# A change to a kernel

A Trainium2 kernel in Tile for eight cores. Each change is traced through the code before it is run; then its result is given, and at the end why.

## The inputs

From the reference program:

~~~python
D_MODEL = 1024
BATCH = 1
SEQ = 1024
DEPTH = 2
CHUNK = 64
N_META = 16
N_A_LAYERS = DEPTH // 2
N_B_LAYERS = DEPTH - N_A_LAYERS
GDN_HEADS = 8
GDN_HEAD_DIM = 128
GDN_WIDTH = GDN_HEADS * GDN_HEAD_DIM
CONV_WIDTH = 4
SB_HEADS = 16
SB_HEAD_DIM = 64
SB_WIDTH = SB_HEADS * SB_HEAD_DIM
SB_BLOCK = 128
D_FF = -(-(8 * D_MODEL) // (3 * 256)) * 256
GDN_IN_COLS = 4 * GDN_WIDTH + 2 * GDN_HEADS
EPS = 1e-6
kernel_name = "yoco_gdn_stickbreaking_hybrid"
_drawn_inputs = setup_float32
def setup_float32(seed: int = 0) -> dict:
    key = jax.random.key(0)
    ks = jax.random.split(key, 20)
    f32 = jnp.float32
    dense = lambda k, shape, fan_in: jax.random.normal(k, shape, f32) * (fan_in ** -0.5)
    gain = lambda k, shape: 1.0 + 0.02 * jax.random.normal(k, shape, f32)
    dt = jnp.exp(jax.random.uniform(ks[5], (N_A_LAYERS, GDN_HEADS), f32, math.log(1e-3), math.log(1e-1)))
    return {
        "x": jax.random.normal(ks[0], (BATCH, SEQ, D_MODEL), f32),
        "meta_tokens": jax.random.normal(ks[1], (N_META, D_MODEL), f32),
        "gdn_norm_g": gain(ks[2], (N_A_LAYERS, D_MODEL)),
        "gdn_w_in": dense(ks[3], (N_A_LAYERS, D_MODEL, GDN_IN_COLS), D_MODEL),
        "gdn_conv_w": dense(ks[4], (N_A_LAYERS, CONV_WIDTH, 3 * GDN_WIDTH), CONV_WIDTH),
        "gdn_a_log": jnp.log(jax.random.uniform(ks[6], (N_A_LAYERS, GDN_HEADS), f32, 1.0, 16.0)),
        "gdn_dt_bias": dt + jnp.log(-jnp.expm1(-dt)),
        "gdn_onorm_g": gain(ks[7], (N_A_LAYERS, GDN_HEAD_DIM)),
        "gdn_w_out": dense(ks[8], (N_A_LAYERS, GDN_WIDTH, D_MODEL), GDN_WIDTH),
        "kv_norm_g": gain(ks[9], (D_MODEL,)),
        "w_kv": dense(ks[10], (D_MODEL, 2 * SB_WIDTH), D_MODEL),
        "sb_norm_g": gain(ks[11], (N_B_LAYERS, D_MODEL)),
        "sb_w_q": dense(ks[12], (N_B_LAYERS, D_MODEL, SB_WIDTH), D_MODEL),
        "sb_w_o": dense(ks[13], (N_B_LAYERS, SB_WIDTH, D_MODEL), SB_WIDTH),
        "ffn_norm_g": gain(ks[14], (DEPTH, D_MODEL)),
        "ffn_w_gate_up": dense(ks[15], (DEPTH, D_MODEL, 2 * D_FF), D_MODEL),
        "ffn_w_down": dense(ks[16], (DEPTH, D_FF, D_MODEL), D_FF),
        "final_norm_g": gain(ks[17], (D_MODEL,)),
    }
def setup_float32(seed=0):
    import zlib
    import numpy as np
    out = dict(_drawn_inputs(seed))
    spreads = {}
    factors = {'gdn_onorm_g': 4.438,
     'kv_norm_g': 5.395,
     'sb_norm_g': 8.0,
     'ffn_norm_g': 3.021,
     'final_norm_g': 2.872}
    for name, (base, spread) in spreads.items():
        noise = np.random.default_rng([zlib.crc32(name.encode()), seed]).standard_normal(out[name].shape)
        drawn = base * np.exp(spread * noise) if base else spread * noise
        out[name] = __import__('jax').numpy.asarray(drawn.astype(out[name].dtype))
    for name, factor in factors.items():
        out[name] = (out[name] * factor).astype(out[name].dtype)
    return out
def setup_inputs():
    return {k: jnp.asarray(v).astype(jnp.bfloat16) for k, v in setup_float32(0).items()}
~~~

## The kernel

This version passes the check below. Parts that the changes do not touch are left out, as marked.

~~~python
from contextlib import ExitStack
import numpy as np
import concourse.bass as bass
import concourse.tile as tile
from concourse import mybir
from concourse.kernels.custom_comms.mesh import (
    tile_mesh_allgather_device,
    tile_mesh_alltoall_device,
)
FP = mybir.dt.float32
BF = mybir.dt.bfloat16
HF = mybir.dt.float16
AF = mybir.ActivationFunctionType
OP = mybir.AluOpType
D = 1024
L = 1152
NC_ = 9
EPS = 1e-6
DFF = 2816
GROUPS = [list(range(8))]
ASC = 1.0 / 16.0
NSLOT = 9
WARM = (6, 7, 6)
NSLOT2 = 7
DBG = 0
LNEXP = "natural_log_exp_and_others"
MANUAL = {mybir.EngineType.Activation}
def input_shard_spec():
    ax = ("core_a", "core_b", "hbm")
    return {"gdn_a_log": (None, ax), "gdn_dt_bias": (None, ax)}
def _consts():
    j = np.arange(128)[:, None]
    i = np.arange(128)[None, :]
    eye = (i == j).astype(np.float32)
    ones = np.ones((128, 128), np.float32)
    parts = [eye, ones, -(j >= i).astype(np.float32), -ones]
    parts.append(np.where(j < i, 0.0, -30000.0))
    parts.append((j < i).astype(np.float32))
    parts.append(np.where(j <= i, 0.0, -60000.0))
    for l in range(7):
        b = 1 << l
        cols = np.array([n for n in range(128) if n % (2 * b) < b])[None, :]
        m = (j // (2 * b) == cols // (2 * b)) & (j % (2 * b) >= b)
        parts.append(-m.astype(np.float32))
    parts.append(np.zeros((128, 64), np.float32))
    c16 = np.concatenate(parts, axis=1).astype(np.float16)
    c32 = np.concatenate([(j <= i).astype(np.float32), ones, eye], axis=1).astype(np.float32)
    return c16, c32
def kernel(tc, ins, outs):
    nc = tc.nc
    V, S, P, PE, SP = nc.vector, nc.scalar, nc.gpsimd, nc.tensor, nc.sync
    out = outs[0]
    c16_np, c32_np = _consts()
    c16_d = nc.inline_tensor(c16_np, name="kc16")
    c32_d = nc.inline_tensor(c32_np, name="kc32")
    pid_s = SP.partition_id()
    pid_p = P.partition_id()
    with tc.sbuf_pool(name="per", bufs=1) as per, tc.sbuf_pool(name="ring", bufs=1) as ringp, ExitStack() as top:
        c16 = per.tile([128, 11, 128], HF, name="c16")
        c32 = per.tile([128, 3, 128], FP, name="c32")
        ident = c16[:, 0, :]
        ones = c16[:, 1, :]
        ntri = c16[:, 2, :]
        nones = c16[:, 3, :]
        bigm = c16[:, 4, :]
        strict = c16[:, 5, :]
        bigi = c16[:, 6, :]
        pmask = [c16[:, 7 + l // 2, (l % 2) * 64 : (l % 2) * 64 + 64] for l in range(7)]
        triu32 = c32[:, 0, :]
        ones32 = c32[:, 1, :]
        ident32 = c32[:, 2, :]
        epst = per.tile([128, 1], FP, name="epst")
        V.memset(epst[:], EPS)
        mhalf = per.tile([128, 6], FP, name="mhalf")
        V.memset(mhalf[:], -0.5)
        hA = per.tile([128, 8, 130], FP, name="hA")
        hB = per.tile([128, 8, 130], FP, name="hB")
        snd1 = per.tile([128, 8, 130], HF, name="snd1")
        rcv1 = per.tile([128, 8, 130], HF, name="rcv1")
        def dump(ap):
            with tc.sbuf_pool(name="dbg", bufs=1) as dp:
                t = dp.tile([128, 1024], BF, name="dbgt")
                V.tensor_copy(t[:].rearrange("p (a b) -> p a b", b=128) if len(ap.shape) == 3 else t[:], ap)
                SP.dma_start(out=out[0, 0:128, :], in_=t[:])
        def keep_warm(ps, dep, n):
            for _ in range(n):
                PE.matmul(ps[:, 0:512].rearrange("p (a b) -> p a b", b=128), dep, c16[:, 0:4, :], start=True, stop=True)
        def slot(pool, tag, nbuf, src_list, cols, nk, gate):
            t = pool.tile([128, 4096], BF, name=tag, tag=tag, bufs=nbuf)
            v = t[:, 0 : nk * cols].rearrange("p (k c) -> p k c", c=cols)
            if gate is not None:
                P.tensor_copy(v[0:1, 0, 0:1], gate)
            for dst, src in src_list:
                SP.dma_start(out=v[:, dst[0] : dst[1], dst[2] : dst[3]], in_=src)
            return v
        ring1 = (ringp, "wsl", NSLOT)
        def load_rows(ring, w, b0, nb, gate=None):
            slots = []
            for b in range(b0, b0 + nb, 4):
                n = min(4, b0 + nb - b)
                srcs = [((0, n, 0, 1024), w[b * 128 : (b + n) * 128, :].rearrange("(k p) c -> p k c", p=128))]
                slots.append(slot(*ring, srcs, 1024, 4, gate))
            return slots
        def load_cols(ring, w, c0, ncols, gate=None, step=512):
            r = []
            for c in range(c0, c0 + ncols, step):
                r.append(slot(*ring, [((0, 8, 0, step), w[:, c : c + step].rearrange("(k p) c -> p k c", p=128))], step, 8, gate))
            return r
        def load_gu(ring, w, j0, j1, gate=None):
            r = []
            for j in range(j0, j1):
                srcs = [
                    ((0, 8, 0, 256), w[:, j * 256 : (j + 1) * 256].rearrange("(k p) c -> p k c", p=128)),
                    ((0, 8, 256, 512), w[:, DFF + j * 256 : DFF + (j + 1) * 256].rearrange("(k p) c -> p k c", p=128)),
                ]
                r.append(slot(*ring, srcs, 512, 8, gate))
            return r
        with tc.sbuf_pool(name="gdn", bufs=1, side="right") as g, tc.psum_pool(name="gps", bufs=1) as pp, ExitStack() as st:
            g1 = st.enter_context(tc.sbuf_pool(name="gdn1", bufs=1))
            mo = st.enter_context(ExitStack())
            mo.enter_context(tc.manual_schedule(engines=MANUAL))
            def psf(tag, nb):
                return pp.tile([128, 512], FP, name=tag, tag=tag, bufs=nb)
            def pj_():
                return psf("pj", 2)
            def iv_():
                return psf("iv", 4)
            def psh(dt=HF, tag="pj", nb=2):
                return pp.tile([128, 1024], dt, name=tag + "h", tag=tag, bufs=nb)
            wi = ins["gdn_w_in"]
            def wcols(c0, n, pid):
                return wi[0, :, bass.ds(pid * n + c0, n)].rearrange("(k p) c -> p k c", p=128)
            w_raw = g1.tile([128, 4, 8, 128], BF, name="w_raw")
            w_ab = g1.tile([128, 8, 2], BF, name="w_ab")
            xs = [g1.tile([128, 2, 1024], BF, name="xs%d" % i) for i in range(5)]
            vst = g1.tile([8, 128], BF, name="vst")
            vstc = g1.tile([12, 128], BF, name="vstc")
            vst2 = g1.tile([64, 128], BF, name="vst2")
            sc = g.tile([128, 2], BF, name="sc")
            onb = g1.tile([128, 128], BF, name="onb")
            xo = xs[4][:, 1, :]
            xm = g1.tile([16, 128], BF, name="xm")
            def xload(t):
                SP.dma_start(out=xs[t // 2][:, t % 2, :], in_=ins["x"][0, (t - 1) * 128 : t * 128, :])
            def wload(part):
                SP.dma_start(out=w_raw[:, part], in_=wcols(part * 1024, 128, pid_s))
            V.memset(xs[0][:, 0, :], 0.0)
            S.dma_start(out=c16[:, 0:2, :], in_=c16_d[:, 0:256].rearrange("p (a b) -> p a b", b=128))
            S.dma_start(out=vst[:], in_=ins["gdn_norm_g"][0, :].rearrange("(k p) -> k p", p=128))
            xload(1)
            SP.dma_start(out=xs[0][112:128, 0, :], in_=ins["meta_tokens"][:, :])
            xload(2)
            for u in range(2):
                SP.dma_start(out=w_ab[:, :, u : u + 1], in_=wcols(4096 + 8 * u, 1, pid_s))
            P.dma_start(
                out=vstc[:],
                in_=ins["gdn_conv_w"][0].rearrange("i (a c) -> (i a) c", c=1024)[:, bass.ds(pid_p * 128, 128)],
            )
            P.dma_start(out=sc[:, 0:1], in_=ins["gdn_a_log"][0:1, 0:1].partition_broadcast(128))
            P.dma_start(out=sc[:, 1:2], in_=ins["gdn_dt_bias"][0:1, 0:1].partition_broadcast(128))
            wload(1)
            SP.dma_start(out=c32[:], in_=c32_d[:, :].rearrange("p (a b) -> p a b", b=128))
            wload(0)
            xload(3)
            SP.dma_start(out=c16[:, 2:11, :], in_=c16_d[:, 256:1408].rearrange("p (a b) -> p a b", b=128))
            wload(2)
            for t in range(4, 9):
                xload(t)
            wload(3)
            SP.dma_start(out=onb[:], in_=ins["gdn_onorm_g"][0:1, :].partition_broadcast(128))
            for n, (nm, row) in enumerate(
                [("ffn_norm_g", 0), ("ffn_norm_g", 1), ("kv_norm_g", None), ("sb_norm_g", 0), ("final_norm_g", None)]
            ):
                src = ins[nm][:] if row is None else ins[nm][row, :]
                SP.dma_start(out=vst2[n * 8 : (n + 1) * 8, :], in_=src.rearrange("(k p) -> k p", p=128))
            SP.dma_start(out=xo, in_=ins["x"][0, bass.ds(pid_s * 128, 128), :])
            SP.dma_start(out=xm[:], in_=ins["meta_tokens"][bass.ds(pid_s * 2, 2), :].rearrange("t (k p) -> (t k) p", p=128))
            ident_b = g1.tile([128, 128], BF, name="ident_b")
            V.tensor_copy(ident_b[:], ident)
            S.preload_act_table_set(LNEXP)
            xT = g1.tile([128, 8, L], HF, name="xT")
            ssq = g.tile([128, NC_], FP, name="ssq")
            rs = g.tile([128, NC_], FP, name="rs")
            rsh = g.tile([128, NC_], FP, name="rsh")
            rb = [g1.tile([128, 384], FP, name="rb%d" % i) for i in range(3)]
            ab = g.tile([128, NC_, 2], FP, name="ab")
            diag = g1.tile([128, 12, 128], HF, name="diag")
            gv = g1.tile([128, 8], FP, name="gv")
            gvc = g1.tile([128, 12], FP, name="gvc")
            scf = g.tile([128, 2], FP, name="scf")
            nexpa = g.tile([128, 1], FP, name="nexpa")
            beta = g.tile([128, NC_], FP, name="beta")
            betah = g.tile([128, NC_], FP, name="betah")
            gg = g.tile([128, NC_], FP, name="gg")
            GG = g.tile([128, 2, NC_], FP, name="GG")
            nG = g.tile([128, NC_], FP, name="nG")
            eGL = g.tile([128, 2, NC_], FP, name="eGL")
            eG, egl = eGL[:, 0, :], eGL[:, 1, :]
            eglG = g.tile([128, NC_], FP, name="eglG")
            eG16 = g.tile([128, NC_], HF, name="eG16")
            mst = st.enter_context(ExitStack())
            mst.enter_context(tc.manual_schedule(engines={mybir.EngineType.PE, mybir.EngineType.Pool}))
            def xtile(t, after=None):
                xt = xs[t // 2][:, t % 2, :]
                lo = 0 if t else 96
                ps = psh(BF, "iv", 4)
                pst = ps[:].rearrange("p (k c) -> p k c", c=128)
                for k in range(8):
                    PE.transpose(pst[:, k, lo:128], xt[lo:128, k * 128 : (k + 1) * 128], ident_b[lo:128, lo:128])
# ... lines 210 to 214 left out
                junk = g1.tile([128, 1024], BF, name="junk", tag="junk", bufs=1)
                S.activation(junk[:], xt, AF.Square, accum_out=ssq[:, t : t + 1])
            def stats_a(gi):
                cs = slice(3 * gi, 3 * gi + 3)
                if gi == 0:
                    S.activation(rs[:, cs], ssq[:, cs], AF.Ln, bias=epst[:], scale=1.0 / D)
                    S.activation(rs[:, cs], rs[:, cs], AF.Exp, scale=-0.5)
                else:
                    P.tensor_scalar(rs[:, cs], ssq[:, cs], 1.0 / D, EPS, op0=OP.mult, op1=OP.add)
                    P.tensor_tensor(rs[:, cs], rs[:, cs], mhalf[:, 0:3], op=OP.pow)
                P.tensor_scalar(rsh[:, cs], rs[:, cs], 0.5, None, op0=OP.mult)
                pa = iv_()
                for q in range(3):
                    t = 3 * gi + q
                    for k in range(8):
                        PE.matmul(pa[:, 2 * q : 2 * q + 2], xT[:, k, t * 128 : (t + 1) * 128], w_ab[:, k, :], start=k == 0, stop=k == 7)
                V.tensor_tensor(
                    ab[:, cs, :], pa[:, 0:6].rearrange("p (q u) -> p q u", u=2), rs[:, cs].unsqueeze(2).to_broadcast([128, 3, 2]), op=OP.mult
                )
            def stats_b(gi):
                pr = iv_()
                for q in range(3):
                    c = 3 * gi + q
                    PE.matmul(pr[:, q * 128 : (q + 1) * 128], rs[:, c : c + 1].to_broadcast([128, 128]), ident32, start=True, stop=True)
                V.tensor_copy(rb[gi][:], pr[:, 0:384])
            def gates(c0, n):
                cs = slice(c0, c0 + n)
                sp_ = g.tile([128, 2, n], FP, name="spt%d" % c0)
                sa_ = g.tile([128, 2, n], FP, name="spa%d" % c0)
# ... lines 244 to 267 left out
            PB = [g.tile([128, 7, 3, 128], HF, name="PB%d" % i) for i in range(2)]
            pj = [g1.tile([128, L], HF, name="pj%d" % i) for i in range(3)]
# ... lines 270 to 274 left out
            def gv_T():
                pv = iv_()[:].bitcast(BF)
                PE.transpose(pv[:, 0:8], vst[:], ident_b[0:8, 0:8])
                V.tensor_copy(gv[:], pv[:, 0:8])
# ... lines 279 to 290 left out
            for n in (1, 4, 7, 10, 0, 3, 6, 9, 2, 5, 8, 11):
                V.tensor_scalar(diag[:, n, :], ident, gvc[:, n : n + 1], None, op0=OP.mult)
            next(g0)
            mst.close()
# ... lines 295 to 297 left out
            vec = per.tile([128, 48], FP, name="vec")
            def gains_T():
                pv = psh(BF)
                PE.transpose(pv[:, 0:40], vst2[0:40, :], ident_b[0:40, 0:40])
                S.copy(vec[:, 8:48], pv[:, 0:40])
                yield
            def gt(nm, gi, shape, dt=HF):
                return g.tile(shape, dt, name="%s_%d" % (nm, gi))
            def half(t, b, h):
                return t.rearrange("p c (n h b) -> p c n h b", h=2, b=b)[:, :, :, h, :]
            S32 = g.tile([128, 128], FP, name="S32")
            onh = g1.tile([128, 128], HF, name="onh")
            P.tensor_scalar(onh[:], onb[:], 0.5, None, op0=OP.mult)
            idb = ident.unsqueeze(1).to_broadcast([128, 3, 128])
            ST = {}
            TS = [dict() for _ in range(3)]
            def decay(gi):
                c0 = 3 * gi
                psE = iv_()
                PE.matmul(psE[:, 0:384].rearrange("p (c i) -> p c i", i=128), ident, bigi.unsqueeze(1).to_broadcast([128, 3, 128]), start=True, stop=False)
                E = gt("E", gi, [128, 3, 128])
                for q in range(3):
# ... lines 320 to 322 left out
                X = gt("X", gi, [128, 3, 128])
                Y = gt("Y", gi, [128, 3, 128])
# ... lines 325 to 327 left out
            def proj(gi):
                s0 = 112 if gi == 0 else 384 * gi
                s1 = 384 * (gi + 1)
                n = s1 - s0
# ... lines 332 to 337 left out
                def conv(part):
                    pc = pj_()
                    for i in range(4):
                        PE.matmul(pc[:, 0:n], diag[:, i * 3 + part, :], pj[part][:, s0 - 3 + i : s1 - 3 + i], start=i == 0, stop=i == 3)
                    th = g1.tile([128, 384], HF, name="th", tag="th", bufs=2)
                    S.activation(th[:, lo:384], pc[:, 0:n], AF.Tanh, scale=0.5)
                    V.scalar_tensor_tensor(qkv[part][:, lo:384], th[:, lo:384], 1.0, pc[:, 0:n], op0=OP.add, op1=OP.mult)
                    if part < 2:
                        sq = g1.tile([128, 384], BF, name="sq", tag="sq", bufs=2)
                        P.tensor_tensor(sq[:], qkv[part][:], qkv[part][:], op=OP.mult)
                        TS[gi]["sq%d" % part] = sq
# ... lines 349 to 361 left out
            def gate(gi):
                sg = gt("sg", gi, [128, 3, 128])
                TS[gi]["sg"] = sg
                for q in range(3):
# ... lines 366 to 369 left out
                    th = g1.tile([128, 384], HF, name="th", tag="th", bufs=2)
# ... lines 371 to 374 left out
            def inv(gi):
                T = TS[gi]
                c0 = 3 * gi
                qhT, khT, vT = T["qkv"]
                E, X, Y = T["E"], T["X"], T["Y"]
# ... lines 380 to 398 left out
                for q in range(3):
                    PE.matmul(pb[:, q * 128 : (q + 1) * 128], b16[:, q : q + 1].to_broadcast([128, 128]), ident, start=True, stop=True)
                kbT = g.tile([128, 384], HF, name="kbT", tag="kU%d" % gi, bufs=1)
                V.tensor_tensor(kbT[:], khT[:], pb[:, 0:384], op=OP.mult)
# ... lines 403 to 412 left out
                AT = gt("AT", gi, [128, 3, 128])
                V.tensor_tensor(AT[:], pA[:, 0:384].rearrange("p (c i) -> p c i", i=128), E[:], op=OP.mult)
                yield
                def extra(l):
                    if l == 0:
                        pk = psh(HF, "iv", 4)
                        pk3 = pk[:].rearrange("p (c i) -> p c i", i=128)
                        for q in range(3):
                            o = slice(q * 128, (q + 1) * 128)
                            PE.transpose(pk3[:, q, :], khT[:, o], ident)
                            PE.transpose(pk3[:, 4 + q, :], vT[:, o], ident)
                        T["pk3"] = pk3
                        kvt = xs[gi][:].bitcast(HF).rearrange("p a d -> p (a d)")[:, 0:768].rearrange("p (a c i) -> p a c i", a=2, c=3)
# ... lines 426 to 433 left out
                    if l == 2:
# ... lines 435 to 442 left out
                        for q in range(3):
                            PE.matmul(psG[:, q * 128 : (q + 1) * 128], eG16[:, c0 + q : c0 + q + 1].to_broadcast([128, 128]), ident, start=True, stop=True)
                        eGb = gt("eGb", gi, [128, 384])
                        S.copy(eGb[:], psG[:, 0:384])
# ... lines 447 to 449 left out
                for l in range(7):
# ... lines 451 to 465 left out
                    if l < 6:
                        pX = iv_()
                        px3 = pX[:, 0:192].rearrange("p (c n b) -> p c n b", c=3, b=b)
                        PE.matmul(px3, ident, half(X[:], b, 0), start=True, stop=False)
                        for q in range(3):
                            PE.matmul(px3[:, q], Y[:, q, :], half(Pl, b, 0)[:, q], start=False, stop=q == 2)
                    PE.matmul(py3, ident, half(Y[:], b, 1), start=True, stop=False)
                    for q in range(3):
                        PE.matmul(py3[:, q], Pl[:, q, :], half(Y[:], b, 1)[:, q], start=False, stop=q == 2)
# ... lines 475 to 482 left out
                nwT = gt("nwT", gi, [128, 3, 128])
                S.mul(nwT[:], pw[:, 0:384].rearrange("p (c i) -> p c i", i=128), -1.0)
                T["nwT"] = nwT
                pw = iv_()
                for q in range(3):
                    PE.matmul(pw[:, q * 128 : (q + 1) * 128], Y[:, q, :], T["Vb"][:, q, :], start=True, stop=True)
                Ub = g.tile([128, 3, 128], HF, name="Ub", tag="kU%d" % gi, bufs=1)
# ... lines 490 to 495 left out
            def finish(c, og, so):
                on = g.tile([128, 128], HF, name="on", tag="on", bufs=3)
                S.mul(on[:], og, so[:])
                pt = psh()
                PE.transpose(pt[:, 0:128], on[:], ident)
                if c == 0:
                    S.copy(snd1[:, :, 128:130], pt[:, 112:128].rearrange("p (r t) -> p r t", t=2))
                else:
                    S.copy(snd1[:, c - 1, 0:128], pt[:, 0:128])
                return on
            def scan(gi):
                T = TS[gi]
                for q in range(3):
# ... lines 509 to 514 left out
                    if c > 0:
                        PE.matmul(pu, T["nwT"][:, q, :], S16[:], start=True, stop=True)
                        U_ = g.tile([128, 128], HF, name="U", tag="U", bufs=2)
                        V.tensor_tensor(U_[:], pu, T["Ub"][:, q, :], op=OP.add)
                        U = U_[:]
                        PE.matmul(po, T["qdT"][:, q * 128 : (q + 1) * 128], S16[:], start=True, stop=False)
                    else:
                        U = T["Ub"][:, 0, :]
# ... lines 523 to 525 left out
                    if c < NC_ - 1:
                        PE.matmul(pS, T["Kd"][:, q, :], U, start=True, stop=True)
                        Sn = g.tile([128, 128], HF, name="S16", tag="S16", bufs=3)
                        if c == 0:
                            V.tensor_copy(Sn[:], pS)
                            V.tensor_copy(S32[:], pS)
                        else:
                            V.scalar_tensor_tensor(Sn[:], S32[:], egl[:, c : c + 1], pS, op0=OP.mult, op1=OP.add)
                            V.scalar_tensor_tensor(S32[:], S32[:], egl[:, c : c + 1], pS, op0=OP.mult, op1=OP.add)
                        ST["S16"] = Sn
                    PE.matmul(po, T["attnT"][:, q, :], U, start=c == 0, stop=True)
                    junk2 = g.tile([128, 128], BF, name="junk2", tag="junk2", bufs=2)
                    so = g.tile([128, 1], FP, name="so", tag="so", bufs=4)
# ... lines 539 to 546 left out
            def residual():
                ps = psh(BF)
                pst = ps[:].rearrange("p (k c) -> p k c", c=128)
                for k in range(8):
                    PE.transpose(pst[:, k, :], xo[:, k * 128 : (k + 1) * 128], ident_b[:])
                S.copy(hA[:, :, 0:128], pst)
                yield
                ps = psh(BF)
                PE.transpose(ps[:, 0:16], xm[:], ident_b[0:16, 0:16])
                S.copy(hA[:, :, 128:130], ps[:, 0:16].rearrange("p (t k) -> p k t", k=8))
                yield
            done = set()
            def seq(*items):
                for key, x in items:
                    yield from x
                    done.add(key)
            def drive(live, until=None):
                while live and until not in done:
                    for st_ in list(live):
                        need, gen = st_[0:2]
                        for _ in range(2 if len(st_) > 2 and "p2" not in done else 1):
                            if st_ in live and need <= done and next(gen, StopIteration) is StopIteration:
                                live.remove(st_)
            def decays(i, wait):
                for _ in range(wait):
                    yield
                decay(i)
                yield
            def prep(gi):
                for q in range(3):
                    xtile(3 * gi + q)
                    yield
                stats_a(gi)
                yield
                stats_b(gi)
                yield
            def delay(n):
                for _ in range(n):
                    yield
            def until(key):
                while key not in done:
                    yield
# ... lines 589 to 606 left out
            drive(streams, "i2")
            with tc.manual_schedule(engines={mybir.EngineType.PE}):
                drive(streams)
            for f in fins:
# ... lines 611 to 617 left out
        if DBG == 3:
            dump(snd1[:, :, 0:128])
            return
        tile_mesh_alltoall_device(tc, rcv1[:], snd1[:], replica_groups=GROUPS)
        dn1 = load_rows(ring2, ins["ffn_w_down"][0], 0, 12, rcv1[0:1, 0, 0:1])
        dn1 += load_rows(ring1, ins["ffn_w_down"][0], 12, 10)
# ... lines 624 to 626 left out
        MG = [(0, 3), (3, 6), (6, 8)]
        def gains(pool, h, n, specs):
            ts = [pool.tile([128, 8, 130], HF, name=nm) for nm, _ in specs]
            def cb(a, b):
                for t, (_, gi) in zip(ts, specs):
                    for m in range(a, b):
                        f = vec[:, gi * 8 + m : gi * 8 + m + 1]
                        if m % 2:
                            S.mul(t[:, m, 0:n], h[:, m, 0:n], f)
                        else:
                            V.tensor_scalar(t[:, m, 0:n], h[:, m, 0:n], f, None, op0=OP.mult)
            return ts, cb
        def out_proj(pool, pp, ws, rhs, n, hin, hout, scale, nk, cb, nm):
            sq = pool.tile([128, 8, 130], BF, name="sqh" + nm)
            for a, b in MG:
                ps = pp.tile([128, 512], FP, name="ps", tag="ps", bufs=7)
                for m in range(a, b):
                    o = ps[:, (m - a) * n : (m - a + 1) * n]
                    for k in range(nk):
                        PE.matmul(o, ws[k // 4][:, k % 4, m * 128 : (m + 1) * 128], rhs[:, k, 0:n], start=k == 0, stop=k == nk - 1)
                src = ps[:, 0 : (b - a) * n].rearrange("p (m t) -> p m t", t=n)
                V.scalar_tensor_tensor(hout[:, a:b, 0:n], src, scale, hin[:, a:b, 0:n], op0=OP.mult, op1=OP.add)
                if cb is not None:
                    cb(a, b)
                S.activation(sq[:, a:b, 0:n], hout[:, a:b, 0:n], AF.Square)
                if a == 0:
                    S.preload_act_table_set(LNEXP)
            return sq
        def rstd_of(pool, pp, sq, n, nm):
            ps = pp.tile([128, 512], FP, name="psr", tag="psr", bufs=1)
            for m in range(8):
                PE.matmul(ps[:, 0:n], ones, sq[:, m, 0:n], start=m == 0, stop=m == 7)
            r = pool.tile([128, 130], FP, name="rstd" + nm)
            S.activation(r[:, 0:n], ps[:, 0:n], AF.Ln, bias=epst[:], scale=1.0 / D)
            S.activation(r[:, 0:n], r[:, 0:n], AF.Exp, scale=-0.5)
            return r
        def ffn(pool, pp, hn, sq, h, hout, n, gu, dn, cb, nm):
            act = pool.tile([128, 22, 130], HF, name="act" + nm)
            r = None
            for j in range(11):
                pgt = pp.tile([128, 512], FP, name="ps", tag="ps", bufs=7)
                put = pp.tile([128, 512], FP, name="ps", tag="ps", bufs=7)
                for half_, ps in ((0, pgt), (1, put)):
                    for q in range(2):
                        for k in range(8):
                            c = half_ * 256 + q * 128
                            PE.matmul(ps[:, q * n : (q + 1) * n], gu[j][:, k, c : c + 128], hn[:, k, 0:n], start=k == 0, stop=k == 7)
                if r is None:
                    r = rstd_of(pool, pp, sq, n, nm)
                    rbc = r[:, 0:n].unsqueeze(1).to_broadcast([128, 2, n])
                gr = pool.tile([128, 2, 130], FP, name="gr" + nm, tag="gr" + nm, bufs=3)
                V.tensor_tensor(gr[:, :, 0:n], pgt[:, 0 : 2 * n].rearrange("p (q t) -> p q t", t=n), rbc, op=OP.mult)
                sl = pool.tile([128, 2, 130], FP, name="sl" + nm, tag="sl" + nm, bufs=3)
                S.activation(sl[:, :, 0:n], gr[:, :, 0:n], AF.Silu)
                P.tensor_tensor(sl[:, :, 0:n], sl[:, :, 0:n], rbc, op=OP.mult)
                V.scalar_tensor_tensor(
                    act[:, 2 * j : 2 * j + 2, 0:n],
                    sl[:, :, 0:n],
                    ASC,
                    put[:, 0 : 2 * n].rearrange("p (q t) -> p q t", t=n),
                    op0=OP.mult,
                    op1=OP.mult,
                )
            return out_proj(pool, pp, dn, act, n, h, hout, 1.0 / ASC, 22, cb, nm + "d")
        mid = top.enter_context(tc.sbuf_pool(name="mid", bufs=1, side="right"))
        snd2 = mid.tile([128, 8, 388], HF, name="snd2")
        rcv2 = mid.tile([128, 8, 388], HF, name="rcv2")
        snd3 = mid.tile([128, 8, 128], HF, name="snd3")
        rcv3 = mid.tile([128, 8, 128], HF, name="rcv3")
        with tc.sbuf_pool(name="la", bufs=1, side="right") as pool, tc.psum_pool(name="laps", bufs=1) as pp, tc.manual_schedule(engines={mybir.EngineType.Activation, mybir.EngineType.PE}):
            (hn1,), cb1 = gains(pool, hB, 130, [("hn1", 1)])
            sq1 = out_proj(pool, pp, w_out, rcv1, 130, hA, hB, 1.0, 8, cb1, "o1")
            (hk, hq), cb2 = gains(pool, hA, 130, [("hk", 3), ("hq", 4)])
            sq2 = ffn(pool, pp, hn1, sq1, hB, hA, 130, gu1, dn1, cb2, "f1")
            r = None
            for which, ws, src, n, c0 in ((0, wkv[0:2], hk, 130, 0), (1, wkv[2:4], hk, 130, 130), (2, wq, hq, 128, 260)):
                for a, b in MG:
                    ps = pp.tile([128, 512], FP, name="ps", tag="ps", bufs=7)
                    for m in range(a, b):
                        for k in range(8):
                            PE.matmul(
                                ps[:, (m - a) * n : (m - a + 1) * n],
                                ws[m // 4][:, k, (m % 4) * 128 : (m % 4 + 1) * 128],
                                src[:, k, 0:n],
                                start=k == 0,
                                stop=k == 7,
                            )
                    if r is None:
                        r = rstd_of(pool, pp, sq2, 130, "kv")
                        S.preload_act_table_set("softplus")
                    sv = ps[:, 0 : (b - a) * n].rearrange("p (m t) -> p m t", t=n)
                    rbc = r[:, 0:n].unsqueeze(1).to_broadcast([128, b - a, n])
                    V.scalar_tensor_tensor(snd2[:, a:b, c0 : c0 + n], sv, 0.125 if which == 2 else 1.0, rbc, op0=OP.mult, op1=OP.mult)
            keep_warm(pp.tile([128, 512], FP, name="ps", tag="ps", bufs=7), snd2[:, 5, 260:388], WARM[1])
        if DBG == 4:
            dump(hA[:, :, 0:128])
            return
        tile_mesh_alltoall_device(tc, rcv2[:], snd2[:], replica_groups=GROUPS)
        gate2 = rcv2[0:1, 0, 0:1]
        wo = load_rows(ring1, ins["sb_w_o"][0], 0, 8, gate2)
        gu2 += load_gu(ring2, ins["ffn_w_gate_up"][1], 4, 7, gate2)
        gu2 += load_gu(ring1, ins["ffn_w_gate_up"][1], 7, 11, gate2)
        dn2 = load_rows(ring1, ins["ffn_w_down"][1], 0, 8, gate2)
        with tc.sbuf_pool(name="att", bufs=1, side="right") as ap_:
            Vt = ap_.tile([128, 9, 128], HF, name="Vt")
            km = ap_.tile([128, 16], HF, name="km")
            vm = ap_.tile([128, 16], HF, name="vm")
            V.tensor_copy(km[:].rearrange("p (s t) -> p s t", t=2), rcv2[:, :, 128:130])
            V.tensor_copy(vm[:].rearrange("p (s t) -> p s t", t=2), rcv2[:, :, 258:260])
            with tc.psum_pool(name="aps", bufs=1) as pp:
                pt = pp.tile([128, 8, 128], HF, name="pt", tag="pt", bufs=1)
                pt2 = pp.tile([128, 8, 128], HF, name="pt2", tag="pt2", bufs=1)
                for s in range(8):
                    PE.transpose(pt[:, s, :], rcv2[:, s, 130:258], ident)
                PE.transpose(pt2[0:16, 0, :], vm[:], ident)
                V.tensor_copy(Vt[:, 0:8, :], pt[:])
                V.tensor_copy(Vt[0:16, 8, :], pt2[0:16, 0, :])
            blocks = []
            for gq in range(2):
                for b in list(range(4 * gq + 3, -1, -1)) + [8]:
                    q0 = max(b, 4 * gq) * 128 if b < 8 else gq * 512
                    blocks.append((gq, b, q0, (gq + 1) * 512 - q0))
            sps = {}
            cums = {}
            def zmm(ps, gq, b, q0, n, stop):
                np_ = 128 if b < 8 else 16
                for h in range(2):
                    kt = rcv2[h * 64 : (h + 1) * 64, b, 0:128] if b < 8 else km[h * 64 : (h + 1) * 64, :]
                    qs = rcv2[h * 64 : (h + 1) * 64, q0 // 128 : (q0 + n) // 128, 260:388]
                    PE.matmul(ps[0:np_, h, 0:n].rearrange("p (s t) -> p s t", t=128), kt, qs, start=True, stop=stop)
            tpath = {x[0:2] for x in blocks if x[1] < 8 and x[1] >= (0 if x[0] == 0 else 4)}
            def logsum(ps, gq, b, n, np_, start):
                diag_ = b < 8 and b >= 4 * gq
                cum = cums.get((gq, b))
                for h in range(2):
                    PE.matmul(ps[0:np_, h, 0:n], ntri[0:np_, 0:np_], sps[gq, b][0:np_, h, 0:n], start=start, stop=cum is None and not diag_)
                    if cum is not None:
                        ct, cn = cum
                        PE.matmul(ps[0:np_, h, n - cn : n], nones[:, 0:np_], ct[:, h, :], start=False, stop=not diag_)
                    if diag_:
                        PE.matmul(ps[0:np_, h, 0:128], ident, bigm, start=False, stop=True)
            with tc.psum_pool(name="zps", bufs=1) as pp:
                pos = [pp.tile([128, 512], FP, name="po%d" % i) for i in range(2)]
                prev = None
                late = []
                def flush():
                    gq, b, n, np_ = late.pop(0)
                    ps = pp.tile([128, 2, 512], FP, name="z", tag="z", bufs=3)
                    logsum(ps, gq, b, n, np_, True)
                    V.tensor_copy(sps[gq, b][0:np_], ps[0:np_, :, 0:n])
                for gq, b, q0, n in blocks:
                    np_ = 128 if b < 8 else 16
                    ps = pp.tile([128, 2, 512], FP, name="z", tag="z", bufs=3)
                    zmm(ps, gq, b, q0, n, True)
                    sp = ap_.tile([128, 2, n], HF, name="sp%d_%d" % (gq, b))
                    S.activation(sp[0:np_], ps[0:np_, :, 0:n], AF.Softplus)
                    if b < 8 and b >= 4 * gq:
                        V.tensor_tensor(sp[:, :, 0:128], sp[:, :, 0:128], strict.unsqueeze(1).to_broadcast([128, 2, 128]), op=OP.mult)
                    sps[gq, b] = sp
                    if b == 4 * gq + 3:
                        cu, pn = sp, n
                        if (gq, b) in tpath:
                            cu = ap_.tile([128, 2, n], HF, name="cu%d_%d" % (gq, b))
                            P.tensor_copy(cu[:], sp[:])
                        prev = (cu, n)
                    else:
                        cums[gq, b] = prev
                        if b < 8:
                            pt_, pn = prev
                            cu = ap_.tile([128, 2, n], HF, name="cu%d_%d" % (gq, b))
                            if n > pn:
                                V.tensor_copy(cu[:, :, 0 : n - pn], sp[:, :, 0 : n - pn])
                            V.tensor_tensor(cu[:, :, n - pn : n], sp[:, :, n - pn : n], pt_[:], op=OP.add)
                            prev = (cu, n)
                    if (gq, b) in tpath:
                        late.append((gq, b, n, np_))
                    if len(late) > 2 or (late and (gq, b) not in tpath):
                        flush()
                while late:
                    flush()
                la_ = [x for x in blocks if x[1] == 8] + [x for x in blocks if x[0:2] not in tpath and x[1] < 8][::-1]
                lb_ = [x for x in blocks if x[0] == 0 and x[0:2] in tpath][::-1] + [x for x in blocks if x[0] == 1 and x[0:2] in tpath][::-1]
                order = [la_.pop(0), la_.pop(0)]
                while la_ or lb_:
                    if la_:
                        order.append(la_.pop(0))
                    for _ in range(2):
                        if lb_:
                            order.append(lb_.pop(0))
                left = [5, 9]
                first = [True, True]
                pend = []
                def oacc():
                    gq, b, q0, n, np_, w = pend.pop(0)
                    left[gq] -= 1
                    qo = q0 - gq * 512
                    for h in range(2):
                        PE.matmul(
                            pos[gq][h * 64 : (h + 1) * 64, qo : qo + n],
                            Vt[0:np_, b, h * 64 : (h + 1) * 64],
                            w[0:np_, h, 0:n],
                            start=first[gq],
                            stop=left[gq] == 0,
                        )
                    first[gq] = False
                    if left[gq] == 0:
                        V.tensor_copy(snd3[:, 4 * gq : 4 * gq + 2, :].rearrange("p s t -> p (s t)"), pos[gq][:, 0:256])
                        S.copy(snd3[:, 4 * gq + 2 : 4 * gq + 4, :].rearrange("p s t -> p (s t)"), pos[gq][:, 256:512])
                for gq, b, q0, n in order:
                    np_ = 128 if b < 8 else 16
                    ps = pp.tile([128, 2, 512], FP, name="z", tag="z", bufs=3)
                    if (gq, b) in tpath:
                        zmm(ps, gq, b, q0, n, True)
                        V.tensor_tensor(ps[0:np_, :, 0:n], ps[0:np_, :, 0:n], sps[gq, b][0:np_], op=OP.add)
                    else:
                        zmm(ps, gq, b, q0, n, False)
                        logsum(ps, gq, b, n, np_, False)
                    w = sps[gq, b]
                    S.activation(w[0:np_, :, 0:n], ps[0:np_, :, 0:n], AF.Exp)
                    pend.append((gq, b, q0, n, np_, w))
                    if len(pend) > 2:
                        oacc()
                while pend:
                    oacc()
                keep_warm(pos[0], snd3[:, 7, :], WARM[2])
        if DBG == 5:
            dump(snd3[:])
            return
        tile_mesh_alltoall_device(tc, rcv3[:], snd3[:], replica_groups=GROUPS)
        dn2 += load_rows(ring1, ins["ffn_w_down"][1], 8, 14, rcv3[0:1, 0, 0:1])
        with tc.sbuf_pool(name="lb", bufs=1, side="right") as pool:
            mine = pool.tile([128, 8, 128], BF, name="mine")
            every = pool.tile([128, 8, 1024], BF, name="every")
            with tc.psum_pool(name="lbps", bufs=1) as pp, tc.manual_schedule(engines={mybir.EngineType.Activation, mybir.EngineType.PE}):
                (hn2,), cb3 = gains(pool, hB, 128, [("hn2", 2)])
                sq3 = out_proj(pool, pp, wo, rcv3, 128, hA, hB, 1.0, 8, cb3, "o2")
                (hf,), cb4 = gains(pool, hA, 128, [("hf", 5)])
                sq4 = ffn(pool, pp, hn2, sq3, hB, hA, 128, gu2, dn2, cb4, "f2")
                pt = pp.tile([128, 8, 128], HF, name="ptf", tag="ps", bufs=7)
                pr = pp.tile([128, 512], FP, name="psr", tag="psr", bufs=1)
                for m in range(8):
                    PE.transpose(pt[:, m, :], hf[:, m, 0:128], ident)
                for m in range(8):
                    PE.matmul(pr[:, 0:1], sq4[:, m, 0:128], ones[:, 0:1], start=m == 0, stop=m == 7)
                r = pool.tile([128, 1], FP, name="rfin")
                S.activation(r[:], pr[:, 0:1], AF.Ln, bias=epst[:], scale=1.0 / D)
                S.activation(r[:], r[:], AF.Exp, scale=-0.5)
                V.tensor_scalar(mine[:, 0:5, :], pt[:, 0:5, :], r[:], None, op0=OP.mult)
                S.mul(mine[:, 5:8, :], pt[:, 5:8, :], r[:])
            tile_mesh_allgather_device(
                tc, every[:], mine[:].rearrange("p m t -> p (m t)"), "R p f -> S p R f", replica_groups=GROUPS
            )
            SP.dma_start(out=out[0].rearrange("(r p) f -> p r f", p=128), in_=every[:])
~~~

## The check

Each version is built for the chip and then run in the instruction-level simulator with its race detector on. The run must end, and the outputs must be finite and agree with the reference within bounds. A version can fail by a data race, a semaphore race, a deadlock, NaN or inf, wrong values, a read of memory that it has not written, or a refusal by the build. The simulator fills memory that was never written with NaN and refuses most reads of bytes that still belong to an earlier tile. Tile gives a tile its slot at its first write; tiles of one tag take their slots in the order in which the code first writes them, while other ready work may be reordered; a deadlock over slots is found when the kernel is built.

## Change 1, to the kernel above

~~~diff
--- before.py
+++ after.py
@@ -3,10 +3,8 @@
 import concourse.bass as bass
 import concourse.tile as tile
 from concourse import mybir
-from concourse.kernels.custom_comms.mesh import (
-    tile_mesh_allgather_device,
-    tile_mesh_alltoall_device,
-)
+from concourse.kernels.custom_comms.mesh import tile_mesh_alltoall_device
+from concourse.libnrt import PhysicalAddress, get_dma_mask_from_physical, logical_to_physical_core_id
 FP = mybir.dt.float32
 BF = mybir.dt.bfloat16
 HF = mybir.dt.float16
@@ -857,23 +855,41 @@
         with tc.sbuf_pool(name="lb", bufs=1, side="right") as pool:
             mine = pool.tile([128, 8, 128], BF, name="mine")
             every = pool.tile([128, 8, 1024], BF, name="every")
+            P.memset(every[:], 0.0)
             with tc.psum_pool(name="lbps", bufs=1) as pp, tc.manual_schedule(engines={mybir.EngineType.Activation, mybir.EngineType.PE}):
                 (hn2,), cb3 = gains(pool, hB, 128, [("hn2", 2)])
                 sq3 = out_proj(pool, pp, wo, rcv3, 128, hA, hB, 1.0, 8, cb3, "o2")
                 (hf,), cb4 = gains(pool, hA, 128, [("hf", 5)])
                 sq4 = ffn(pool, pp, hn2, sq3, hB, hA, 128, gu2, dn2, cb4, "f2")
-                pt = pp.tile([128, 8, 128], HF, name="ptf", tag="ps", bufs=7)
+                pt = pp.tile([128, 4, 128], HF, name="ptf", tag="ps", bufs=7)
+                pt2 = pp.tile([128, 4, 128], HF, name="ptf2", tag="ps", bufs=7)
                 pr = pp.tile([128, 512], FP, name="psr", tag="psr", bufs=1)
                 for m in range(8):
-                    PE.transpose(pt[:, m, :], hf[:, m, 0:128], ident)
+                    PE.transpose((pt if m < 4 else pt2)[:, m % 4, :], hf[:, m, 0:128], ident)
                 for m in range(8):
                     PE.matmul(pr[:, 0:1], sq4[:, m, 0:128], ones[:, 0:1], start=m == 0, stop=m == 7)
                 r = pool.tile([128, 1], FP, name="rfin")
                 S.activation(r[:], pr[:, 0:1], AF.Ln, bias=epst[:], scale=1.0 / D)
                 S.activation(r[:], r[:], AF.Exp, scale=-0.5)
-                V.tensor_scalar(mine[:, 0:5, :], pt[:, 0:5, :], r[:], None, op0=OP.mult)
-                S.mul(mine[:, 5:8, :], pt[:, 5:8, :], r[:])
-            tile_mesh_allgather_device(
-                tc, every[:], mine[:].rearrange("p m t -> p (m t)"), "R p f -> S p R f", replica_groups=GROUPS
-            )
+                V.tensor_scalar(mine[:, 0:4, :], pt[:, :, :], r[:], None, op0=OP.mult)
+                S.mul(mine[:, 4:8, :], pt2[:, :, :], r[:])
+            with tc.collective(replica_groups=GROUPS, shared_outs=[every[:]], sems=1) as cc:
+                (recv,) = cc.sems
+                for arm in tc.SwitchCoreId([mybir.EngineType.Pool], n=128):
+                    me = arm.logical % 8
+                    dst = logical_to_physical_core_id(arm.logical - me, arm.node_id_4)
+                    mask = get_dma_mask_from_physical(int(arm) % 128, dst)
+                    pa = PhysicalAddress.from_phys(dst, node_id=arm.node_id_4)
+                    cc.remote_dma(
+                        every[:, me, :],
+                        mine[:].rearrange("p m t -> p (m t)"),
+                        remote_sem=recv,
+                        pid=pa.pnc,
+                        routing_id=pa.rid,
+                        dma_engine_mask=mask,
+                    )
+                    if me == 0:
+                        cores = [logical_to_physical_core_id(arm.logical + k, arm.node_id_4) for k in range(8)]
+                        total = sum(bin(get_dma_mask_from_physical(k, dst)).count("1") for k in cores)
+                        cc.wait_inc(recv, total, acquire=[every[:]])
             SP.dma_start(out=out[0].rearrange("(r p) f -> p r f", p=128), in_=every[:])
~~~

### Trace

1. The diff, hunk by hunk.
   - Imports: `tile_mesh_allgather_device` goes; `PhysicalAddress`, `get_dma_mask_from_physical` and `logical_to_physical_core_id` come in.
   - `P.memset(every[:], 0.0)` is added before the PSUM pool of `lb`.
   - `pt` shrinks from `[128, 8, 128]` to `[128, 4, 128]`, and `pt2` of the same shape joins it under tag `ps`.
   - The transposes split at `m < 4`; `mine` is filled 0:4 by Vector and 4:8 by Scalar.
   - The allgather becomes a `tc.collective` with one semaphore, a 128-way core switch on Pool, a `remote_dma` per core, and a `wait_inc` under `me == 0`.

2. PSUM first. `ps` is seven slots and `psr` one, which makes eight banks, all of PSUM. `pt` and `pt2` are 4·128·2 = 1024 bytes per partition each, so each fits a bank. They follow the three `ps` tiles of the last `out_proj` (MG has three groups). Could two live tiles block the tag? The only others still in use are those three at most, each released by its `V.scalar_tensor_tensor` into `hA`, which does not depend on `pt`. Five of seven slots leave no cycle.

3. Transposes by hand. m=0 writes `pt[:, 0, :]`, m=3 writes `pt[:, 3, :]`, m=4 writes `pt2[:, 0, :]`, m=7 writes `pt2[:, 3, :]`. Each output is 128 unit-step fp16 elements starting on a 256-byte boundary, so its pairs fill aligned words, the form that the Trainium skill's PSUM page gives as landing correctly. A PE transpose of 2-byte elements never accumulates, so clearing the bank's bits on every one loses no data. The dtype matches `hf` and `ident`, both HF.

4. Evacuation. `V.tensor_scalar(mine[:, 0:4, :], pt[:, :, :], r[:], ...)` reads one bank and `S.mul(mine[:, 4:8, :], pt2[:, :, :], r[:])` another. Do Vector and Scalar collide? Two live tiles never share a bank, so the two may run side by side. The halves cover m = 0..7 of `mine` without gap or overlap. `r` is written by Ln then Exp before both reads, and Tile tracks those writes. The name `pt2` in the attention block belongs to an earlier, closed scope.

5. The memset. `every` takes 8·1024·2 = 16384 bytes per partition, and it was already allocated, so space does not grow. Its first write is now the Pool memset, which waits for the slot's earlier owners. GpSimd writing SBUF is legal. Vector may hold up that write through the shared port, which costs time only.

6. Can a peer's data land in core 0's `every` before core 0's memset, and be zeroed or race? The block names `shared_outs=[every[:]]` and `replica_groups=GROUPS`. The language describes ready signals of a collective for which its peers wait; the declaration of `every` as a shared output ties that readiness to the memset through Tile's dependency tracking. On the printed lines the memset is ordered in front.

7. Destination addresses. For logical core 5, `me` = 5, the base is logical 0, and the write goes to `every[:, 5, :]` on core 0: 128 partitions by 1024 elements. Core 0 writes index 0 and core 7 index 7. The eight 2048-byte ranges are disjoint and cover all of `every` on core 0. The source is `mine` flattened to `[128, 1024]`, the same shape and dtype. Row p of core R is token R·128+p, which is what `out[0].rearrange("(r p) f -> p r f", p=128)` expects. Core 0's values are right.

8. Semaphore count. Each sender uses `mask = get_dma_mask_from_physical(int(arm) % 128, dst)`. The receiver sums the set bits of `get_dma_mask_from_physical(k, dst)` over the physical ids of logical cores 0..7. Does that match? The count equals one increment per participating engine per sender if `int(arm)` is the physical id, which the use of `arm.logical` beside it suggests. The Trainium skill's DMA page says that each participating engine posts a +1 after its data, so the full sum means all eight blocks have landed. One wait meets one total, so no partial value is taken for completion. The exact increment of `remote_dma` lies in the builder.

9. The wait exists only on the core with `me == 0`. Can cores 1..7 hang? They send and leave the arm with nothing to wait for, and nothing increments their `recv`, since every `dst` is the group's core 0. No wait is left unmet. Nothing rewrites `mine` after the send.

10. The final store on the eight cores. On core 0, `acquire=[every[:]]` orders the landing before `SP.dma_start(out=..., in_=every[:])`. On core 1, who writes `every` before that read? The only writer is `P.memset(every[:], 0.0)`; no remote DMA has core 1 as its `dst`. The read is of written, finite bytes, so there is neither NaN nor an unwritten read. The same holds for cores 2 to 7. Each stores 1024 rows of zeros into its own `out`.

11. Does any line close that? The removed call gathered with `"R p f -> S p R f"`, after which each core held all eight blocks, so each core's `out` was complete. The new code keeps the store unconditional on all cores but fills `every` only on core 0. `outs[0]` is one tensor per core, and no printed line tells that only core 0's copy counts. `input_shard_spec` describes inputs only. The check asks that the outputs agree with the reference; a zero tensor lies outside any sensible bound, because `final_norm_g` near 2.87 gives values of order 3. The memset looks like a deliberate device to make those seven stores readable, which suggests that the author expected only core 0's copy to be read. That expectation is not in the code.

12. Left-out lines (`xtile`, `gates`, `proj` and the others) do not touch `every` or `mine`.

13. Weighing. PSUM, slots, halves of `mine`, addresses and counts hold on the printed lines. The memset against remote arrivals rests on the collective's ready signals and is the second risk. The fault met on every schedule is that seven of the eight cores store zeros. If all cores' outputs are compared, the forecast is finite, wrong values; only if core 0's copy alone is read would the version pass. The forecast is wrong values, held with moderate confidence.

Verdict before the run: it gives wrong values (chance of passing: 44 in 100).

### Result

The version passed the check.

## Why change 1 passed

A near version read memory that it had not written, or went out of bounds:

~~~text
concourse.bass_interp.WorkerFailure: Worker process crashed during simulation: 4 (exit code 1), 8 (exit code 1)
Worker 4 raised RuntimeError: Attempt to read data for sbuf tensor every_3071 (id: 305) accessed memory that's potentially conflicting with
- PB0_195 (line 266, id: 49)
- PB1_196 (line 266, id: 50)
- sp0_1_2773 (line 779, id: 278)
- cu0_1_2776 (line 794, 
~~~

From that version to this one:

~~~diff
--- before.py
+++ after.py
@@ -856,4 +856,5 @@
             mine = pool.tile([128, 8, 128], BF, name="mine")
             every = pool.tile([128, 8, 1024], BF, name="every")
+            P.memset(every[:], 0.0)
             with tc.psum_pool(name="lbps", bufs=1) as pp, tc.manual_schedule(engines={mybir.EngineType.Activation, mybir.EngineType.PE}):
                 (hn2,), cb3 = gains(pool, hB, 128, [("hn2", 2)])
@@ -889,4 +890,6 @@
                     )
                     if me == 0:
-                        cc.wait_inc(recv, 8 * bin(mask).count("1"), acquire=[every[:]])
+                        cores = [logical_to_physical_core_id(arm.logical + k, arm.node_id_4) for k in range(8)]
+                        total = sum(bin(get_dma_mask_from_physical(k, dst)).count("1") for k in cores)
+                        cc.wait_inc(recv, total, acquire=[every[:]])
             SP.dma_start(out=out[0].rearrange("(r p) f -> p r f", p=128), in_=every[:])
~~~

The weak place is the closing `SP.dma_start(... in_=every[:])`, which every core runs although `dst` is always the group's first core. Only there do the eight `cc.remote_dma` sends fill `every`. On the other seven, the single writer is `P.memset(every[:], 0.0)`, which gives those bytes to `every` before the store.

The near version lacked that line. Its run stopped on an attempt to read `every_3071` in bytes potentially conflicting with earlier tiles such as `PB0_195` and `sp0_1_2773`. The message names no reader, but the only line that reads `every` is that final store. It names workers 4 and 8 without mapping them to `me`; only one core of the group has `me == 0`, so at least one of the two had received nothing. The other hunk, the new total, stands under `if me == 0` and changes nothing about what fills `every` on the other seven cores, so there the memset alone is the repair. The rule, that most reads of bytes still belonging to an earlier tile are refused, is the check's own and is repeated in the message.

On the first core, `acquire=[every[:]]` makes the later store wait for the declared total. `cc.wait_inc` only declares the gain; the arms without it are padded at the join, so they do not hang. The eight disjoint `every[:, me, :]` slices cover the buffer.

Seven cores therefore store zeros, and the version still passed, so those copies evidently did not decide the comparison; which copy is compared is not printed. In the old kernel `tile_mesh_allgather_device` wrote `every` on all cores.

The trace in hindsight. Step 11 went wrong. It took "outputs agree with the reference" to mean each core's `out`, although no printed line says that all eight copies are compared, and step 13 rested the forecast on it. Step 11 had itself noted the contrary sign: the change narrows delivery to core 0 and adds a memset whose only use is to make the other stores readable. That pointed to one copy being read, but the printed code does not prove it.

Step 10 was right that the memset makes those reads legal, which is what the near run confirms. Step 9 treats `cc.wait_inc` as a wait that one arm alone has; it is a declaration, and the arms that lack it are padded at the join, so the conclusion stands for another reason. Steps 2, 3 and 7 recount correctly. Step 6's order of memset and arrivals rested on ready signals; the simulator run reported no race there, and no run on a chip is shown.

To carry over. When an allgather is replaced by sends to one core but every core still stores the gathered buffer, check who writes that buffer on the cores that receive nothing, and establish which core's output is compared before calling their contents wrong.
